# A change to a kernel

A Trainium2 kernel in raw Bass. Each change is traced through the code before it is run; then its result is given, and at the end why.

## The inputs

From the reference program:

~~~python
D_MODEL = 1024
BATCH = 1
SEQ = 128
DEPTH = 1
DEC_BATCH = 1
DEC_SEQ = 1024
PAST_LEN = 128
GRID_W = 64
RWKV_HEADS = 8
RWKV_HEAD_DIM = 64
RWKV_WIDTH = RWKV_HEADS * RWKV_HEAD_DIM
DECAY_LORA = 64
ICLR_LORA = 64
GATE_LORA = 128
N_DIRS = 2
FOURIER_GROUPS = 4
FOURIER_GROUP_DIM = 128
FOURIER_WIDTH = FOURIER_GROUPS * FOURIER_GROUP_DIM
N_BRANCHES = 2
D_FF = 2816
N_MOD = 9
NORM_EPS = 1e-6
GN_EPS = 64e-5
OFF_WD = 3 * RWKV_WIDTH
OFF_AD = OFF_WD + N_DIRS * DECAY_LORA
OFF_GD = OFF_AD + N_DIRS * ICLR_LORA
OFF_F = OFF_GD + GATE_LORA
OFF_GATE = OFF_F + FOURIER_WIDTH
PROJ_W = OFF_GATE + N_BRANCHES * D_MODEL
kernel_name = "hybrid_rwkv7_fnet_macaron_diffusion_step"
_drawn_inputs = setup_inputs
def setup_inputs(seed: int = 0) -> dict:
    key = jax.random.key(seed)
    ks = iter(jax.random.split(key, 40))
    nrm = lambda shape, s: jax.random.normal(next(ks), shape, jnp.float32) * s
    L, D = DEPTH, D_MODEL
    st_shape = (DEC_BATCH, DEPTH, RWKV_HEADS, RWKV_HEAD_DIM, RWKV_HEAD_DIM)
    conv = nrm((L, 3, 3 * RWKV_WIDTH), 0.2)
    conv = conv.at[:, 1].add(1.0)
    return {
        "x_prompt": nrm((BATCH, SEQ, D), 1.0),
        "x_sample": nrm((DEC_BATCH, DEC_SEQ, D), 1.0),
        "state_rwkv_fwd": nrm(st_shape, 0.5),
        "state_rwkv_bwd": nrm(st_shape, 0.5),
        "c": nrm((DEC_BATCH, D), 1.0),
        "c_ctx": nrm((D,), 1.0),
        "ada_w": nrm((L, D, N_MOD * D), 0.5 * D ** -0.5),
        "ada_b": nrm((L, N_MOD * D), 0.01),
        "norm_w": 1.0 + nrm((L, 3, D), 0.02),
        "ffn1_w13": nrm((L, D, 2 * D_FF), D ** -0.5),
        "ffn1_w2": nrm((L, D_FF, D), D_FF ** -0.5),
        "ffn2_w13": nrm((L, D, 2 * D_FF), D ** -0.5),
        "ffn2_w2": nrm((L, D_FF, D), D_FF ** -0.5),
        "w_in": nrm((L, D, PROJ_W), D ** -0.5),
        "gate_b": nrm((L, N_BRANCHES, D), 0.1),
        "conv_rkv": conv,
        "w0": nrm((L, N_DIRS, RWKV_WIDTH), 2.0) - 2.0,
        "w_up": nrm((L, N_DIRS, DECAY_LORA, RWKV_WIDTH), 0.5 * DECAY_LORA ** -0.5),
        "a0": nrm((L, N_DIRS, RWKV_WIDTH), 0.5),
        "a_up": nrm((L, N_DIRS, ICLR_LORA, RWKV_WIDTH), 0.5 * ICLR_LORA ** -0.5),
        "g_up": nrm((L, GATE_LORA, RWKV_WIDTH), GATE_LORA ** -0.5),
        "k_k": 0.85 + nrm((L, RWKV_WIDTH), 0.1),
        "k_a": 1.0 + nrm((L, RWKV_WIDTH), 0.1),
        "r_k": nrm((L, RWKV_HEADS, RWKV_HEAD_DIM), 0.1),
        "lnx_w": 1.0 + nrm((L, RWKV_WIDTH), 0.02),
        "lnx_b": nrm((L, RWKV_WIDTH), 0.02),
        "w_o_rwkv": nrm((L, RWKV_WIDTH, D), RWKV_WIDTH ** -0.5),
        "w_fourier": nrm((L, FOURIER_WIDTH, D), FOURIER_WIDTH ** -0.5),
        "w_out": nrm((L, D, D), D ** -0.5),
        "final_norm": 1.0 + nrm((D,), 0.02),
    }
def setup_inputs(seed=0):
    import zlib
    import numpy as np
    out = dict(_drawn_inputs(seed))
    spreads = {}
    factors = {'state_rwkv_fwd': 8.0,
     'state_rwkv_bwd': 8.0,
     'gate_b': 7.455,
     'lnx_w': 8.0,
     'lnx_b': 8.0,
     'final_norm': 2.932}
    for name, (base, spread) in spreads.items():
        noise = np.random.default_rng([zlib.crc32(name.encode()), seed]).standard_normal(out[name].shape)
        drawn = base * np.exp(spread * noise) if base else spread * noise
        out[name] = __import__('jax').numpy.asarray(drawn.astype(out[name].dtype))
    for name, factor in factors.items():
        out[name] = (out[name] * factor).astype(out[name].dtype)
    return out
~~~

## The kernel

This version passes the check below. Parts that the changes do not touch are left out, as marked.

~~~python
from contextlib import ExitStack, contextmanager
import numpy as np
import concourse.bass as bass
from concourse import mybir
ALU = mybir.AluOpType
ACT = mybir.ActivationFunctionType
F32 = mybir.dt.float32
F32R = mybir.dt.float32r
P = 128
D = 1024
KT = D // P
T_CTX = 128
T_LAT = 1024
T = T_CTX + T_LAT
CH = 384
NC = T // CH
F_TILES = 2816 // P
HEADS, HD = 8, 64
W = HEADS * HD
CT = W // P
# ... lines 21 to 29 left out
J_END = 35
# ... lines 31 to 34 left out
for _name, _n in (("ada_b", 72), ("norm_w", 24), ("final_norm", 8), ("gate_b", 16), ("conv", 36),
                  ("w0", 8), ("a0", 8), ("k_k", 4), ("k_a", 4), ("r_k", 4), ("lnx_w", 4),
# ... lines 37 to 42 left out
class Kit:
    def __init__(self, nc, ctx, dram):
# ... lines 45 to 50 left out
        self.gate = self.resident("gate", [P, 3, KT, 2])
        self.ones = self.resident("ones", [P, P])
        self.eps = self.resident("eps", [P, 2])
# ... lines 54 to 56 left out
    def sem(self, name):
        s = self.nc.alloc_semaphore(name)
        self.stage_sems.append(s)
        return s
# ... lines 61 to 66 left out
    def col(self, name, i=0, n=1):
        a = PACK[name][0]
        return self.vec[:, a + i:a + i + n]
# ... lines 70 to 76 left out
def run(nc, parts):
    with nc.Block() as block:
        @block.sync
        def _(sp):
            for part in parts:
                part.sync(sp)
        @block.scalar
        def _(act):
            for part in parts:
                part.scalar(act)
        @block.vector
        def _(dve):
            for part in parts:
                part.vector(dve)
        @block.gpsimd
        def _(pool):
            for part in parts:
                part.gpsimd(pool)
        @block.tensor
        def _(pe):
            for part in parts:
                part.tensor(pe)
class Roots:
    SQ = 3
    def __init__(self, kit, ctx, tag, prev, banks, n_inv):
        self.kit, self.nc, self.prev, self.banks, self.n_inv = kit, kit.nc, prev, banks, n_inv
        buf = lambda name, shape: ctx.enter_context(kit.nc.sbuf_tensor(f"{name}_{tag}", shape, F32))
        self.sq = buf("square", [P, 2, self.SQ, CH])
# ... lines 105 to 114 left out
    def square(self, eng, owner, c, i):
# ... lines 116 to 136 left out
    def root(self, act, c):
        act.wait_ge(self.stat_done, KT * (c + 1))
        self.nc.scalar.activation(self.inv[:, c % self.n_inv], self.kit.banks[self.banks[c]][:, 0:CH], ACT.Sqrt,
                                  scale=1.0 / D, bias=self.kit.eps[:, 0:1]).then_inc(self.rms_ready, 1)
# ... lines 141 to 145 left out
class Following(Roots):
# ... lines 147 to 150 left out
        buf = lambda name, shape: ctx.enter_context(kit.nc.sbuf_tensor(f"{name}_n{n}", shape, F32))
# ... lines 152 to 160 left out
    def affine(self, c, k, cond):
# ... lines 162 to 216 left out
    def high(self, act, m):
        c, k = divmod(m, KT)
        act.wait_ge(self.xn_ready, m + 1)
        for cond, a, b in segments(c):
            scale, shift = self.affine(c, k, cond)
# ... lines 222 to 224 left out
        if m % 2 == 0:
            self.full_free(act, m)
            for cond, a, b in segments(c):
                scale, shift = self.affine(c, k, cond)
# ... lines 229 to 231 left out
    def scalar(self, act, first_high):
        for i in range(4):
            self.square(act, 0, 0, i)
        act.wait_ge(self.prev.g_ready, self.prev.pairs * 6)
        first_high()
        self.root(act, 0)
        for i in range(3):
            self.square(act, 0, 1, i)
        for m in range(3):
            self.high(act, m)
        self.square(act, 0, 1, 3)
        for m in range(3, 6):
            self.high(act, m)
        self.root(act, 1)
        self.square(act, 0, 2, 0)
        self.square(act, 0, 2, 1)
        self.high(act, 6)
        self.square(act, 0, 2, 2)
        self.high(act, 7)
        self.square(act, 0, 2, 3)
        for m in range(KT, NC * KT):
            if m == KT + 3:
                act.wait_ge(self.xn_ready, KT)
                self.root(act, 2)
            self.high(act, m)
    def odd_full(self, pool, m):
# ... lines 258 to 260 left out
        for cond, a, b in segments(c):
            ins = self.nc.gpsimd.tensor_scalar(self.full[m % DEEP][:, a:b], self.xn[m % DEEP][:, a:b],
                                               *self.affine(c, k, cond), ALU.mult, ALU.add)
        ins.then_inc(self.full_ready[1], 1)
    def pool(self, pool):
        for i in range(4):
            self.square(pool, 1, 0, i)
        for i in range(3):
            self.square(pool, 1, 1, i)
        for m in range(NC * KT):
# ... lines 271 to 274 left out
            if m == 1:
                self.square(pool, 1, 1, 3)
            if m in (3, 5, 6, 7):
                self.square(pool, 1, 2, (3, 5, 6, 7).index(m))
    def tensor(self, pe):
        self.stats(pe, 2)
class Opening:
# ... lines 282 to 288 left out
    def __init__(self, kit, ctx, scratch, tag):
        nc = kit.nc
        self.nc = nc
        with ExitStack() as before:
            self.first = before.enter_context(nc.sbuf_tensor("ada_first", [P, 2, 4, 2, D], F32))
# ... lines 294 to 298 left out
        self.kit, self.n, self.h_hi, self.h_lo = kit, 0, h_hi, h_lo
        buf = lambda name, shape: scratch.enter_context(nc.sbuf_tensor(f"{name}_n0", shape, F32))
        self.sq = buf("square", [P, 3, 2, CH])
# ... lines 302 to 316 left out
        self.S = {q: kit.sem(q) for q in names}
# ... lines 318 to 335 left out
        kit = self.kit
# ... lines 337 to 412 left out
    def scalar(self, act, split_weights):
        nc, kit, S = self.nc, self.kit, self.S
# ... lines 415 to 421 left out
        def root(c):
            act.wait_ge(self.stat_done, KT * (c + 1))
            nc.scalar.activation(self.inv[:, c], kit.banks[4 + c][:, 0:CH], ACT.Sqrt, scale=1.0 / D,
                                 bias=kit.eps[:, 0:1]).then_inc(self.rms_ready, 1)
# ... lines 426 to 428 left out
        for c in range(NC):
            root(c)
# ... lines 431 to 443 left out
    def pool(self, pool):
        nc, kit, S = self.nc, self.kit, self.S
        nc.gpsimd.memset(self.cs[:], 0.0).then_inc(S["cond_cleared"], 1)
        nc.gpsimd.memset(kit.ones[:], 1.0).then_inc(S["ones_ready"], 1)
        nc.gpsimd.memset(kit.eps[:, 0:1], NORM_EPS).then_inc(S["ones_ready"], 1)
        nc.gpsimd.memset(kit.eps[:, 1:2], GN_EPS).then_inc(S["ones_ready"], 1)
# ... lines 450 to 479 left out
        S = self.S
# ... lines 481 to 502 left out
        nc, kit = self.nc, self.kit
# ... lines 504 to 508 left out
    def gates(self, n, ready):
        kit = self.kit
        self.nc.vector.tensor_scalar(kit.gate[:, n], kit.mod[:, 3 * n + 2], 1.0 if n == 1 else 0.5, None, ALU.mult)\
# ... lines 512 to 525 left out
        nc, kit, S = self.nc, self.kit, self.S
# ... lines 527 to 556 left out
def hidden_stage(kit, tag, tiles, ku, w_up, w_down, norm, moving, combine, gate, prev=None, after=None):
# ... lines 558 to 571 left out
    part = Part()
    part.tiles, part.pairs, part.up_done, part.x_added, part.g_ready, part.w_ready = \
        tiles, pairs, up_done, x_added, g_ready, w_ready
    with ExitStack() as ctx:
        buf = lambda name, shape, dt=F32: ctx.enter_context(nc.sbuf_tensor(f"{name}_{tag}", shape, dt))
# ... lines 577 to 638 left out
        def scalar(act):
            def high(q, f, slot, pair, first):
# ... lines 641 to 647 left out
            def step(i, par, c, early, last):
# ... lines 649 to 658 left out
                for q, ahead in SPLITS[par, c]:
                    if not (last and par + ahead == 2):
                        high(q, i * 2 + (par + ahead), (par + ahead) % 2, i, early and par + ahead < 2)
            def first_weights():
                for q in "ab":
                    high(q, 0, 0, 0, True)
# ... lines 665 to 687 left out
        def vector(dve):
            def add_to_x(i, c, d):
                dve.wait_ge(down_done, i * 24 + (c * 8 + d + 1))
                for cond, a, b in segments(c):
                    xs = kit.x[:, d, c * CH + a:c * CH + b]
                    ins = nc.vector.scalar_tensor_tensor(xs, kit.banks[4 + d % 4][:, a:b],
                                                         kit.gate[:, gate, d, cond:cond + 1], xs,
# ... lines 695 to 745 left out
            part.follow.beside_vector(dve, lambda c, d: add_to_x(pairs - 1, c, d))
# ... lines 747 to 764 left out
        def tensor(pe):
# ... lines 766 to 791 left out
            def down(i, c, first=False, stats=None):
# ... lines 793 to 795 left out
                for d in range(KT):
# ... lines 797 to 804 left out
                    if d == 3 and stats is not None:
                        part.follow.stats(pe, stats)
# ... lines 807 to 830 left out
    part.engines(sync, scalar, vector, gpsimd, tensor)
    if prev:
        prev.follow = norm_part
    return part
# ... lines 835 to 846 left out
def ffn(kit, tag, n, w13, w2, prev=None):
# ... lines 848 to 855 left out
class Constants:
    def __init__(self, kit, ctx):
        self.squares = ctx.enter_context(kit.nc.sbuf_tensor("squares", [P, 2, P], F32))
        self.ident, self.pair_ones = self.squares[:, 0], self.squares[:, 1]
# ... lines 860 to 864 left out
def projection(kit, mix, x_saved, cst, kd_sum, streams, v_back, g_last, prev):
# ... lines 866 to 876 left out
    S = {q: kit.sem("wo_" + q) for q in names}
# ... lines 878 to 883 left out
    part = lambda c: slice(c * CH, (c + 1) * CH)
# ... lines 885 to 891 left out
    with ExitStack() as ctx:
        buf = lambda name, shape, dt=F32: ctx.enter_context(nc.sbuf_tensor(name, shape, dt))
# ... lines 894 to 910 left out
        def sync(sp):
# ... lines 912 to 915 left out
            for dst, src in ((cst.squares, "squares"), (lora_w, "lora_up")):
# ... lines 917 to 919 left out
            def load_keys(kc):
# ... lines 921 to 923 left out
                sp.dma_start(kk[:, kc % 2], mix[CT + kc]).then_inc(kk_in[kc % 2], 16)
# ... lines 925 to 931 left out
            for p in range(J_END):
# ... lines 933 to 936 left out
                if conv_index(p) is not None:
                    sp.wait_ge(conv_done, conv_index(p) + 1)
                    sp.dma_start(mix[j][:, 0:T_CTX], row[:, par, 1:T_CTX + 1]).then_inc(row_stored[par], 16)
                    sp.dma_start(mix[j][:, T_CTX:T], row[:, par, T_CTX + 3:T + 3]).then_inc(row_stored[par], 16)
                else:
# ... lines 942 to 948 left out
                    sp.dma_start(mix[j], row[:, par, 0:T]).then_inc(row_stored[par], 16)
# ... lines 950 to 953 left out
                if p == 3:
                    rows_stored(2)
                    for m in range(2):
                        for d in range(2):
                            sp.dma_start(lora[LORA * m:LORA * (m + 1), d], mix[J_WD + m][LORA * d:LORA * (d + 1)])\
# ... lines 959 to 965 left out
                if w == 0:
# ... lines 967 to 972 left out
                    sp.dma_start(k_row, mix[CT + ct]).then_inc(S["k_in"], 16)
                    if ct + 1 < CT:
                        load_keys(ct + 1)
                if w == 3:
# ... lines 977 to 982 left out
                    sp.dma_start(r_row, mix[ct]).then_inc(S["r_in"], 16)
# ... lines 984 to 991 left out
        def scalar(act):
            def high(p, first=False):
# ... lines 994 to 997 left out
            def first_weights():
                high(0, True)
                high(1, True)
            norm.scalar(act, first_weights)
            def learning(ct, d, c):
# ... lines 1003 to 1006 left out
                for m, (dst, name, ready) in enumerate(((rates[:, d], "w0", "lam_ready"), (learn[:, d], "a0", "a_ready"))):
                    act.wait_ge(S["lora_done"], 2 * n + m + 1)
                    src, bias = bank[6 + m], kit.col(name, d * CT + ct)
                    if d == 0:
                        ins = nc.scalar.activation(dst[:, part(c)], src[:, 0:CH], ACT.Sigmoid, bias=bias)
# ... lines 1012 to 1019 left out
            def kept(ct, d):
                act.wait_ge(S["a_ready"], 6 * ct + (3 if d else 6))
                nc.scalar.activation(keep[:, d], learn[:, d], ACT.Identity, scale=kit.col("k_a", ct),
                                     bias=cst.one_minus_ka[:, ct:ct + 1]).then_inc(S["tka_ready"], 1)
# ... lines 1024 to 1032 left out
            def square(kc):
# ... lines 1034 to 1037 left out
            def root(kc, c):
                act.wait_ge(S["kk_summed"], kc * NC + c + 1)
                nc.scalar.activation(sq[:, part(c)], bank[6 + c % 2][:, 0:CH], ACT.Sqrt).then_inc(S["kk_rooted"], 1)
            for p in range(J_END):
# ... lines 1042 to 1047 left out
                for c in range(NC):
# ... lines 1049 to 1057 left out
                    elif j in (J_WD, J_AD, J_GD):
                        func = {J_WD: ACT.Tanh, J_AD: ACT.Copy, J_GD: ACT.Sigmoid}[j]
                        ins = nc.scalar.activation(row[:, par, part(c)], src[:, 0:CH], func)
# ... lines 1061 to 1068 left out
                    else:
                        ins = nc.scalar.activation(row[:, par, part(c)], src[:, 0:CH], ACT.Sigmoid,
                                                   bias=kit.col("gate_b", j - J_GATE))
                    ins.then_inc(evicted, 1)
                    if c == 0 and 2 <= p + 1 < J_END:
                        high(p + 1)
                    if (p, c) == (W_AT - 2, 0):
                        square(0)
                    if (p, c) == (W_AT - 1, 0):
                        root(0, 0)
                        root(0, 1)
                    if (p, c) == (W_AT - 1, 2):
                        root(0, 2)
                    if w is None:
                        continue
                    if w == 1:
                        if c == 0:
                            kept(ct, 1)
                        if c == 1 and ct + 1 < CT:
                            square(ct + 1)
                    if w == 2:
                        if c == 0:
                            kept(ct, 0)
                        if c == 2 and ct + 1 < CT:
                            root(ct + 1, 0)
                            root(ct + 1, 1)
                    if w == 3 and c == 1:
                        if ct + 1 < CT:
                            root(ct + 1, 2)
# ... lines 1098 to 1108 left out
        def vector(dve):
# ... lines 1110 to 1113 left out
            nc.vector.tensor_scalar(cst.one_minus_ka[:], kit.col("k_a", 0, CT), -1.0, 1.0,
# ... lines 1115 to 1117 left out
            def convolve(p):
# ... lines 1119 to 1125 left out
                nc.vector.tensor_scalar(out, padded[:, par, 0:T + 2], kit.col("conv", j), None, ALU.mult)\
                    .then_inc(tap_done, 1)
                for t in (1, 2):
                    dve.wait_ge(tap_done, q * 2 + t)
                    ins = nc.vector.scalar_tensor_tensor(out, padded[:, par, t:T + 2 + t], kit.col("conv", 12 * t + j),
                                                         out, ALU.mult, ALU.add)
                    ins.then_inc(tap_done if t == 1 else conv_done, 1)
            def scale(kc):
                dve.wait_ge(kk_in[kc % 2], 16 * (kc // 2 + 1))
                nc.vector.tensor_scalar(kk[:, kc % 2], kk[:, kc % 2], kit.col("k_k", kc), None, ALU.mult)\
                    .then_inc(S["kk_scaled"], 1)
            def divide(kc, chunks=range(NC)):
                for c in chunks:
                    m, v = kc * NC + c + 1, sq[:, part(c)]
# ... lines 1140 to 1144 left out
                    nc.vector.tensor_tensor(kk[:, kc % 2, part(c)], kk[:, kc % 2, part(c)], v, ALU.mult)\
# ... lines 1146 to 1254 left out
        def tensor(pe):
            norm.tensor(pe)
            def lora_up(ct, d, c):
# ... lines 1258 to 1263 left out
                for m, ready in enumerate(("lam_ready", "a_ready")):
                    pe.wait_ge(S[ready], n)
                    rows = slice(LORA * m, LORA * (m + 1))
                    nc.tensor.matmul(bank[6 + m][:, 0:CH], lora_w[rows, d, ct * P:(ct + 1) * P], lora[rows, d, part(c)],
                                     start=True, stop=True).then_inc(S["lora_done"], 1)
            def sums(kc, c):
# ... lines 1270 to 1274 left out
                nc.tensor.matmul(bank[6 + c % 2][:, 0:CH], cst.pair_ones, sq[:, part(c)], start=True, stop=True)\
                    .then_inc(S["kk_summed"], 1)
            def product(p, c):
# ... lines 1278 to 1284 left out
                for k in range(KT):
                    cols, toks = slice(k * P, (k + 1) * P), part(c)
# ... lines 1287 to 1295 left out
            for p in range(2, J_END):
                for c in range(NC):
# ... lines 1298 to 1302 left out
                    if w == 2 and c < 2 and ct + 1 < CT:
                        sums(ct + 1, c)
                    if w == 3 and c == 1 and ct + 1 < CT:
                        sums(ct + 1, 2)
                    if p == W_AT - 1:
                        if c == 0:
                            pe.wait_ge(const_loaded, 32)
                            sums(0, 0)
                            sums(0, 1)
                        if c == 2:
                            sums(0, 2)
# ... lines 1314 to 1322 left out
def scans(kit, cst, streams, v_rows, n_blocks, x_blocks, o, g_last, states_in, states_out, prev):
# ... lines 1324 to 1330 left out
    S = {q: kit.sem("sc_" + q) for q in names}
# ... lines 1332 to 1340 left out
    with ExitStack() as ctx:
        buf = lambda name, shape, dt=F32: ctx.enter_context(nc.sbuf_tensor("sc_" + name, shape, dt))
# ... lines 1343 to 1654 left out
        def tensor(pe):
# ... lines 1656 to 1682 left out
            def turn_values(n):
# ... lines 1684 to 1690 left out
                for ct in range(CT):
                    ins = nc.tensor.transpose(bank[7][:, ct * P:(ct + 1) * P], vs[:, n % BKV, ct], cst.ident)
                ins.then_inc(S["full7"], 1)
            def turn_keys(n, c):
                fill7(n, f"kb{c}")
                for ct in range(CT):
                    ins = nc.tensor.transpose(bank[7][:, ct * P:(ct + 1) * P],
                                              bk[:, n % BKV, ct, 2 * c:2 * c + 2].rearrange("p q t -> p (q t)"), cst.ident)
                ins.then_inc(S["full7"], 1)
            def turn_a(n):
# ... lines 1701 to 1703 left out
                for ct in range(CT):
                    ins = nc.tensor.transpose(bank[4][:, ct * P:(ct + 1) * P], ar[:, n % AR, 0, ct], cst.ident)
# ... lines 1706 to 1757 left out
                return ins
            for m in slots:
                n, k = m + 1, m + 4
                if live(k):
                    within(k, 0)
                if live(m):
                    correct(m, 0)
                if n == 0:
                    pe.wait_ge(S["preset"], 7)
                if live(n):
                    pe.wait_ge(x_in[n % 2], 128 * (n // 2 + 1))
                    pe.wait_ge(S["n45_ready"], 2 * n + 1)
                    if n:
                        fill6(n, "q4")
                    fill7(n, "y")
                    for ct, e, h in heads:
                        q_done = next_to(n, 0, xy16[:, n % 2, 1], h, False)
                        y_done = before_chunk(n, h, ct, e)
                    q_done.then_inc(S["full6"], 1)
                    y_done.then_inc(S["full7"], 1)
                if live(m):
                    for ct, e, h in heads:
                        read_out(m, 0, ct, e)
                    write(m, 0)
                    outputs(m, 0)
                if live(k):
                    within(k, 1)
                if live(n):
                    inverses_of_32(n)
                if live(m):
                    correct(m, 1)
                if live(n):
                    turn_a(n)
                    fill6(n, "q5")
                    pe.wait_ge(S["n45_ready"], 2 * n + 2)
                    fill7(n, "kb0")
                for ct, e, h in heads:
                    if live(n):
                        q_done = next_to(n, 1, y_wide, h, True)
                    if live(m):
                        read_out(m, 1, ct, e)
                if live(n):
                    q_done.then_inc(S["full6"], 1)
                if live(m):
                    write(m, 1)
                    outputs(m, 1)
                if live(n):
                    turn_keys(n, 0)
                    fill6(n, "x64")
                    for h in range(HEADS):
                        for c in range(2):
                            ins = product(bank[6], q_plus, x_wide, h, 1 - c, c)
                    ins.then_inc(S["full6"], 1)
                    turn_keys(n, 1)
                    pe.wait_ge(S["a_out"], n + 1)
                    pe.wait_ge(S["free6"], f6(n, "x64"))
                    for ct, e, h in heads:
                        for c in range(2):
                            ins = mm(bank[4 + c][half(e), ct * CK:(ct + 1) * CK], a_tall[half(c), ct, e],
                                     x_wide[half(c), h], start=True, stop=True)
                            if h == HEADS - 1:
                                ins.then_inc(S["wa_done"], 1)
                if live(m + 2):
                    turn_values(m + 2)
                if live(n):
                    if n:
                        pe.wait_ge(S["u_act"], 2 * n)
                        pe.wait_ge(S["u_dve"], 2 * n)
                    for ct, e, h in heads:
                        for c in range(2):
                            ins = mm(bank[e][half(c), ct * HD:(ct + 1) * HD], x_wide[half(c), h], y[half(c), h],
                                     start=(ct == 0), stop=False, skip_group_check=True)
                    ins.then_inc(S["wy_done"], 1)
    part = Part()
    part.engines(sync, scalar, vector, gpsimd, tensor)
    return part
def head_norm(kit, cst, mix, o, kd_sum, o_hi, o_lo, waves):
    nc = kit.nc
    s = {q: kit.sem("hn_" + q) for q in (
        "loaded", "mean_done", "centered", "rk_ones", "rk_ready", "squared", "var_done", "rooted", "inverted", "scaled",
# ... lines 1838 to 1849 stand in the diff
        bank = lambda m, q: kit.banks[4 * (m % 2) + q][:, 0:CH]
        waves_bank = lambda u: kit.banks[4 * (u % 2) + 3]
        def skewed(stages):
            for t in range(steps + max(lag for lag, _ in stages)):
                for lag, piece in stages:
                    if 0 <= t - lag < steps:
# ... lines 1856 to 1867 stand in the diff
            sp.dma_start(waves.dft[:], kit.dram["dft_latents"]).then_inc(s["dft_in"], 16)
        def tensor(pe):
            def sums(m):
                if m >= 2:
                    pe.wait_ge(s["rooted"], m - 1)
                nc.tensor.matmul(bank(m, 0), cst.pair_ones, at(o, m), start=True, stop=True).then_inc(s["mean_done"], 1)
            def variance(m):
# ... lines 1875 to 1881 stand in the diff
                nc.tensor.matmul(bank(m, 1), rk_ones[:, ct_of(m)], at(kd_sum, m), start=True, stop=True)\
                    .then_inc(s["bonus_done"], 1)
            def gate(m):
                if m >= 2:
                    pe.wait_ge(s["gated"], m - 1)
                elif m == 0:
                    pe.wait_ge(s["loaded"], 32)
                nc.tensor.matmul(bank(m, 2), g_up[:, ct_of(m) * P:(ct_of(m) + 1) * P], gd[:, part(m)],
                                 start=True, stop=True).then_inc(s["gate_done"], 1)
            def channels(u):
                if u >= 11:
                    return
                pe.wait_ge(s["f_in"], 32)
                if u >= 2:
                    pe.wait_ge(s["g_ready"], u - 1)
                out = waves_bank(u)
                if u < 2:
                    for q in range(2):
                        ins = nc.tensor.matmul(out[:, q * 2 * FD:(q + 1) * 2 * FD], f[:, 2 * u + q, 0:T_CTX], cs[:],
                                               start=True, stop=True)
                for q in range(FG):
                    if u == 2:
                        ins = nc.tensor.matmul(out[0:2, q * FD:(q + 1) * FD], f[:, q, T_CTX:T_CTX + 512:256], cs[:, 0:FD],
                                               start=True, stop=True)
                    if u > 2:
                        i, odd = (u - 3) % 4, (u - 3) // 4
                        ins = nc.tensor.matmul(out[:, q * FD:(q + 1) * FD],
# ... lines 1909 to 1915 stand in the diff
                act.wait_ge(s["rk_ready"], m + 1)
                nc.scalar.activation(at(r, m), at(o, m), ACT.Square).then_inc(s["squared"], 1)
            def root(m):
                act.wait_ge(s["var_done"], m + 1)
                nc.scalar.activation(at(r, m), bank(m, 0), ACT.Sqrt, scale=1.0 / HD, bias=kit.eps[:, 1:2])\
                    .then_inc(s["rooted"], 1)
            def affine(m):
                act.wait_ge(s["scaled"], m + 1)
                nc.scalar.activation(at(r, m), at(o, m), ACT.Identity, scale=kit.col("lnx_w", ct_of(m)),
                                     bias=kit.col("lnx_b", ct_of(m))).then_inc(s["affine"], 1)
            def high(m):
                act.wait_ge(s["gated"], m + 1)
                nc.scalar.activation(at(o_hi, m), at(o, m), ACT.Copy).then_inc(s["hi_ready"], 1)
            def channels(u):
                if u >= 11:
                    return
                act.wait_ge(s["g_done"], u + 1)
                src = waves_bank(u)
                if u < 2:
                    for q in range(2):
                        ins = nc.scalar.activation(waves.g_ctx[:, :, 2 * u + q], src[:, q * 2 * FD:(q + 1) * 2 * FD]
                                                   .rearrange("p (a t) -> p a t", a=2), ACT.Copy)
                elif u == 2:
                    ins = nc.scalar.activation(waves.g_left[0:2, :], src[0:2, :], ACT.Copy)
# ... lines 1940 to 1946 stand in the diff
                nc.vector.scalar_tensor_tensor(at(o, m), bank(m, 0), -1.0 / HD, at(o, m), ALU.mult, ALU.add)\
                    .then_inc(s["centered"], 1)
            def normed(m):
                dve.wait_ge(s["rooted"], m + 1)
                nc.vector.reciprocal(at(kd_sum, m), at(r, m)).then_inc(s["inverted"], 1)
                dve.wait_ge(s["inverted"], m + 1)
                nc.vector.tensor_tensor(at(o, m), at(o, m), at(kd_sum, m), ALU.mult).then_inc(s["scaled"], 1)
            def bonus(m):
                dve.wait_ge(s["bonus_done"], m + 1)
                dve.wait_ge(v_loaded[ct_of(m)], 16)
                nc.vector.tensor_tensor(at(v, m), bank(m, 1), at(v, m), ALU.mult).then_inc(s["bonus_v"], 1)
            def gated(m):
                dve.wait_ge(s["with_bonus"], m + 1)
                dve.wait_ge(s["gate_done"], m + 1)
# ... lines 1961 to 1972 stand in the diff
                nc.gpsimd.tensor_tensor(at(v, m), at(v, m), at(r, m), ALU.add).then_inc(s["with_bonus"], 1)
            def low(m):
                pool.wait_ge(s["hi_ready"], m + 1)
                nc.gpsimd.tensor_tensor(at(o_lo, m), at(o, m), at(o_hi, m).bitcast(F32), ALU.subtract)\
                    .then_inc(s["lo_ready"], 1)
            skewed([(0, weighted), (2, with_bonus), (3, low)])
    part_of = Part()
    part_of.engines(sync, scalar, vector, gpsimd, tensor)
    part_of.s, part_of.steps = s, steps
    return part_of
class Waves:
    def __init__(self, kit, before):
        nc = kit.nc
        buf = lambda name, shape: before.enter_context(nc.sbuf_tensor(name, shape, F32))
        self.g = buf("fo_g", [P, 8, FG * FD])
        self.g_ctx, self.g_left = buf("fo_g_ctx", [P, 2, FG, FD]), buf("fo_g_left", [P, FG * FD])
    def matrices(self, kit, ctx):
        with ExitStack() as before:
            self.dft = before.enter_context(kit.nc.sbuf_tensor("fo_dft", [P, DFT_W], F32))
        self.dft_lo = ctx.enter_context(kit.nc.sbuf_tensor("fo_dft_lo", [P, DFT_LEFT], F32R))
        ctx.enter_context(kit.nc.sbuf_tensor("fo_dft_rest", [P, DFT_W - DFT_LEFT], F32))
        self.dft_ctx = ctx.enter_context(kit.nc.sbuf_tensor("fo_dft_ctx", [P, 2, T_CTX], F32))
def fourier(kit, waves, f_hi, f_lo, x_saved, prev):
    nc = kit.nc
    s = {q: kit.sem("fo_" + q) for q in (
        "ctx_done", "ctx_ready", "hi", "lo", "left_hi", "left_lo", "done", "odd_ready", "whole", "out_hi", "out_lo",
        "ctx_hi", "ctx_lo", "x_in")}
    with ExitStack() as ctx:
        buf = lambda name, shape, dt=F32: ctx.enter_context(nc.sbuf_tensor(name, shape, dt))
        dft, dft_lo, g, g_left = waves.dft, waves.dft_lo, waves.g, waves.g_left
        dft_hi, left_rows = buf("fo_dft_hi", [P, DFT_LEFT], F32R), buf("fo_left_rows", [P, 512], F32R)
        g_hi, g_lo = buf("fo_g_hi", [P, 8, FG * FD], F32R), buf("fo_g_lo", [P, 8, FG * FD], F32R)
        left_hi, left_lo = buf("fo_left_hi", [P, FG * FD], F32R), buf("fo_left_lo", [P, FG * FD], F32R)
        ctx_out = buf("fo_ctx_out", [P, FG * T_CTX])
        odd, whole = buf("fo_odd", [P, 2, 512]), buf("fo_whole", [P, 2, T_LAT])
        bank = kit.banks
        ORDER = [4, 5, 6, 7, 0, 1, 2, 3]
        cols = lambda i: slice(512 * i, 512 * i + 512)
        by_group = lambda v: v.rearrange("p (g t) -> p g t", g=FG)
        def sync(sp):
            sp.wait_ge(prev.s["lo_ready"], prev.steps)
            for k in range(KT):
                sp.dma_start(kit.x[:, k], x_saved[k]).then_inc(s["x_in"], 16)
        def tensor(pe):
            pe.wait_ge(prev.s["dft_in"], 32)
            pe.wait_ge(prev.s["g_ready"], 11)
            for q in range(FG):
                for p in range(2):
                    ins = nc.tensor.matmul(bank[3][:, q * P:(q + 1) * P], waves.g_ctx[:, p, q], waves.dft_ctx[:, p],
                                           start=(p == 0), stop=(p == 1))
            ins.then_inc(s["ctx_done"], 1)
            for q in (0, 3, 1, 2):
                extra, ch = bank[4 + q][:, 0:512:256], slice(q * FD, (q + 1) * FD)
                if q < 3:
                    pe.wait_ge(prev.s[("rooted", "bonus_v", "gated")[q]], prev.steps)
                for i in range(4):
                    at = DFT_EXTRA + 2 * i
                    nc.tensor.matmul(extra, g[:, i, ch], dft[:, at:at + 2], start=(i == 0), stop=False, skip_group_check=True)
                nc.tensor.matmul(extra, waves.g_left[0:2, ch], dft[0:2, DFT_LEFT:DFT_EXTRA:256], start=False, stop=False,
                                 skip_group_check=True)
            for q in range(FG):
                ch = slice(q * FD, (q + 1) * FD)
                if q == 3:
                    pe.wait_ge(s["ctx_ready"], 1)
                for n, i in enumerate(ORDER):
                    if q == 0:
                        pe.wait_ge(s["lo"], 2 * n + 2)
                    out = bank[q if i < 4 else 4 + q]
                    for m, (w, v) in enumerate(((g_lo, dft_hi), (g_hi, dft_lo), (g_hi, dft_hi))):
                        nc.tensor.matmul(out[:], w[:, i, ch], v[:, cols(i)], start=(n == 4 and m == 0), stop=(n == 3 and m == 2),
                                         skip_group_check=True)
                if q == 0:
                    pe.wait_ge(s["left_lo"], 1)
                for w in (left_lo, left_hi):
                    ins = nc.tensor.matmul(bank[q][:], w[0:2, ch], left_rows[0:2, :], start=False, stop=(w is left_hi),
                                           skip_group_check=True)
                ins.then_inc(s["done"], 1)
        def scalar(act):
            copy = lambda out, src: nc.scalar.activation(out, src, ACT.Copy)
            act.wait_ge(prev.s["dft_in"], 32)
# ... lines 2053 to 2111 left out
    part = Part()
    part.engines(sync, scalar, vector, gpsimd, tensor)
    part.s, part.before = s, prev.s
    return part
class Merge:
    on_pool = True
    def __init__(self, kit, mix):
        self.kit, self.nc, self.mix = kit, kit.nc, mix
# ... lines 2120 to 2124 left out
    def load(self, sp, f, slot, first, g32_ready):
        if not first:
            self.kit.hold(sp, g32_ready, f * 3 - 3)
        for b in range(2):
            sp.dma_start(self.gates[:, slot, b], self.mix[f + (J_GATE + KT * b)]).then_inc(self.loaded[slot], 16)
# ... lines 2130 to 2148 left out
def merge(kit, mix, halves, after):
    return hidden_stage(kit, "merge", KT, CT, (kit.dram["w_rwkv"], kit.dram["w_fourier"]), kit.dram["w_out"],
                 None, halves, Merge(kit, mix), 1, after=after)
def final_norm(kit, out, prev):
    nc = kit.nc
    scaled, stored = kit.sem("fn_scaled"), kit.sem("fn_stored")
    with ExitStack() as ctx:
# ... lines 2156 to 2158 left out
        def scale(dve, m):
            c, k = divmod(m, KT)
            nc.vector.scalar_tensor_tensor(at(y, k, c), at(kit.x, k, c), kit.col("final_norm", k), norm.inv[:, c],
# ... lines 2162 to 2179 left out
        def scalar(act):
            for c in range(NC):
                for i in range(4):
                    norm.square(act, 0, c, i)
                norm.root(act, c)
# ... lines 2185 to 2189 left out
        def gpsimd(pool):
            for c in range(NC):
                for i in range(4):
                    norm.square(pool, 1, c, i)
# ... lines 2194 to 2199 left out
def program(nc, dram, y_out, states_out):
    scratch = lambda name, shape, dt=F32: nc.dram_tensor(name, shape, dt).ap()
    mix, x_saved = scratch("mix", (J_END, P, T)), scratch("x_saved", (KT, P, T))
# ... lines 2203 to 2205 left out
    with ExitStack() as ctx:
        kit = Kit(nc, ctx, dram)
        mixer = ExitStack()
        with ExitStack() as decays:
            with kit.stage():
                first = ffn(kit, "ffn1", 0, "ffn1_w13", "ffn1_w2")
                cst = Constants(kit, mixer)
                o, kd_sum = kit.x[:, 0:CT], kit.x[:, CT:KT]
                g_last = decays.enter_context(nc.sbuf_tensor("g_last", [P, 2, CT, T // CK], F32))
                second = projection(kit, mix, x_saved, cst, kd_sum, streams, v_back, g_last, first)
                third = scans(kit, cst, streams, (mix[2 * CT:3 * CT], v_back), n_blocks, x_blocks, o, g_last,
# ... lines 2217 to 2224 left out
        with kit.stage():
            with ExitStack() as ctx_fourier:
                waves.matrices(kit, ctx_fourier)
                of_heads = head_norm(kit, cst, mix, o, kd_sum, *halves[0], waves)
                mixed = fourier(kit, waves, *halves[1], x_saved, of_heads)
            merged = merge(kit, mix, halves, mixed)
# ... lines 2231 to 2269 left out
def kernel(x_prompt, x_sample, state_rwkv_fwd, state_rwkv_bwd, c, c_ctx, ada_w, ada_b, norm_w, ffn1_w13, ffn1_w2,
           ffn2_w13, ffn2_w2, w_in, gate_b, conv_rkv, w0, w_up, a0, a_up, g_up, k_k, k_a, r_k, lnx_w, lnx_b,
# ... lines 2272 to 2275 left out
    vectors = dict(ada_b=ada_b, norm_w=norm_w, final_norm=final_norm, gate_b=gate_b, conv=conv_rkv, w0=w0, a0=a0,
                   k_k=k_k, k_a=k_a, r_k=r_k, lnx_w=lnx_w, lnx_b=lnx_b)
    rows = [a(vectors[n]).reshape(-1, P) for n in PACK if n != "c"] + [a(c_ctx).reshape(-1, P), a(c).reshape(-1, P)]
    features, context, latents = dft_arrays()
    pair_ones = np.kron(np.eye(2, dtype=np.float32), np.ones((HD, HD), np.float32))
# ... lines 2281 to 2285 left out
    arrays = {
# ... lines 2287 to 2297 left out
        "masks": mask_array(), "reset": reset_array(), "squares": np.stack([np.eye(P, dtype=np.float32), pair_ones], 1),
# ... lines 2299 to 2311 left out
~~~

## The check

Each version is built for the chip and then run in the instruction-level simulator with its race detector on. The run must end, and the outputs must be finite and agree with the reference within bounds. A version can fail by a data race, a semaphore race, a deadlock, NaN or inf, wrong values, a read of memory that it has not written, or a refusal by the build. The simulator fills memory that was never written with NaN and refuses most reads of bytes that still belong to an earlier tile.

## Change 1, to the kernel above

~~~diff
--- before.py
+++ after.py
@@ -1838,12 +1838,14 @@
         "affine", "bonus_done", "bonus_v", "with_bonus", "gate_done", "gated", "hi_ready", "lo_ready",
         "f_in", "dft_in", "g_done", "g_ready")}
     r_loaded, v_loaded = ([kit.sem(f"hn_{q}_loaded{ct}") for ct in range(CT)] for q in "rv")
+    r_first = [kit.sem(f"hn_r_first{c}") for c in range(NC)]
     with ExitStack() as ctx:
         buf = lambda name, shape, dt=F32: ctx.enter_context(nc.sbuf_tensor(name, shape, dt))
         r, v = buf("hn_r", [P, CT, T]), buf("hn_v", [P, CT, T])
         gd, g_up = buf("hn_gd", [P, T]), buf("hn_g_up", [P, W])
         rk_ones = buf("hn_rk_ones", [P, CT, P])
         f, cs = buf("fo_f", [P, FG, T]), buf("fo_cs", [P, 2 * FD])
+        one_root = buf("hn_one_root", [P, 1])
         steps = CT * NC
         ct_of, part = (lambda m: m // NC), (lambda m: slice(m % NC * CH, m % NC * CH + CH))
         at = lambda a, m: a[:, ct_of(m), part(m)]
@@ -1856,12 +1858,16 @@
                         piece(t - lag)
         def sync(sp):
             for ct in range(CT):
-                sp.dma_start(r[:, ct], mix[ct]).then_inc(r_loaded[ct], 16)
+                if ct == 0:
+                    for c in range(NC):
+                        sp.dma_start(r[:, 0, part(c)], mix[0][:, part(c)]).then_inc(r_first[c], 16)
+                else:
+                    sp.dma_start(r[:, ct], mix[ct]).then_inc(r_loaded[ct], 16)
+                sp.dma_start(v[:, ct], mix[2 * CT + ct]).then_inc(v_loaded[ct], 16)
                 if ct == 0:
                     sp.dma_start(g_up[:], kit.dram["g_up"]).then_inc(s["loaded"], 16)
                     sp.dma_start(gd[:], mix[J_GD]).then_inc(s["loaded"], 16)
-                sp.dma_start(v[:, ct], mix[2 * CT + ct]).then_inc(v_loaded[ct], 16)
-                if ct == 0:
+                if ct == 1:
                     sp.dma_start(cs[:], kit.dram["dft_features"]).then_inc(s["f_in"], 16)
                     sp.dma_start(f[:], mix[J_F:J_GATE].rearrange("c p t -> p c t")).then_inc(s["f_in"], 16)
             sp.dma_start(waves.dft_ctx[:], kit.dram["dft_context"]).then_inc(s["dft_in"], 16)
@@ -1875,7 +1881,7 @@
                 pe.wait_ge(s["squared"], m + 1)
                 nc.tensor.matmul(bank(m, 0), cst.pair_ones, at(r, m), start=True, stop=True).then_inc(s["var_done"], 1)
             def bonus(m):
-                pe.wait_ge(s["rk_ones"], CT)
+                pe.wait_ge(s["rk_ones"], ct_of(m) + 1)
                 pe.wait_ge(s["rk_ready"], m + 1)
                 if m >= 2:
                     pe.wait_ge(s["bonus_v"], m - 1)
@@ -1909,7 +1915,7 @@
                                                f[:, q, T_CTX + 512 * (1 - odd):][:, i * P:(i + 1) * P],
                                                cs[:, odd * FD:(odd + 1) * FD], start=True, stop=True)
                 ins.then_inc(s["g_done"], 1)
-            skewed([(0, sums), (1, bonus), (1, variance), (2, gate), (2, channels)])
+            skewed([(0, sums), (1, variance), (1, bonus), (2, gate), (4, channels)])
         def scalar(act):
             def square(m):
                 act.wait_ge(s["centered"], m + 1)
@@ -1940,7 +1946,8 @@
                 else:
                     ins = nc.scalar.activation(waves.g[:, u - 3], src[:], ACT.Copy)
                 ins.then_inc(s["g_ready"], 1)
-            skewed([(0, square), (1, root), (2, channels), (2, affine), (3, high)])
+            nc.scalar.activation(one_root[:], kit.eps[:, 0:1], ACT.Sqrt)
+            skewed([(0, square), (1, root), (2, affine), (3, high), (4, channels)])
         def vector(dve):
             def center(m):
                 dve.wait_ge(s["mean_done"], m + 1)
@@ -1961,12 +1968,12 @@
                 nc.vector.tensor_tensor(at(o, m), bank(m, 2), at(v, m), ALU.mult).then_inc(s["gated"], 1)
             skewed([(0, center), (2, bonus), (3, gated), (1, normed)])
         def gpsimd(pool):
-            for ct in range(CT):
-                nc.gpsimd.tensor_scalar(rk_ones[:, ct], cst.pair_ones, kit.col("r_k", ct), None, ALU.mult)\
-                    .then_inc(s["rk_ones"], 1)
             def weighted(m):
-                pool.wait_ge(r_loaded[ct_of(m)], 16)
+                pool.wait_ge(r_loaded[ct_of(m)] if ct_of(m) else r_first[m], 16)
                 nc.gpsimd.tensor_tensor(at(kd_sum, m), at(r, m), at(kd_sum, m), ALU.mult).then_inc(s["rk_ready"], 1)
+                if m % NC == 0:
+                    nc.gpsimd.tensor_scalar(rk_ones[:, ct_of(m)], cst.pair_ones, kit.col("r_k", ct_of(m)), None, ALU.mult)\
+                        .then_inc(s["rk_ones"], 1)
             def with_bonus(m):
                 pool.wait_ge(s["affine"], m + 1)
                 pool.wait_ge(s["bonus_v"], m + 1)
~~~

### Trace

1. The hunks, in order.
- Setup: adds `r_first`, three semaphores, and `one_root`, [P, 1] in SBUF.
- `sync`: row 0 of `r` arrives as three 384-column DMAs on `r_first[c]`. `v[:, ct]` is issued before `g_up` and `gd`. `cs` and `f` move to `ct == 1`.
- PE `bonus`: the `rk_ones` wait becomes `ct_of(m) + 1`.
- PE order: `variance` now precedes `bonus` at lag 1, and `channels` moves to lag 4.
- ACT: a Sqrt into `one_root` comes first, and `channels` moves to lag 4, last.
- Pool: the `rk_ones` products move behind `weighted(0)`, `(3)`, `(6)`, `(9)`, and `weighted` waits on `r_first[m]` for row 0.

2. Split load of `r`. `part(c)` is 0:384, 384:768 and 768:1152, which covers T = 1152. `weighted(0..2)` waits on `r_first[0..2]` for 16, one DMA per semaphore, so a full count means all data landed. `weighted(3)` waits on `r_loaded[1]`. Nothing printed waits on `r_loaded[0]`, which is no longer raised. The other users of `at(r, m)` come behind: `square` waits on `rk_ready` m+1. Each element has a writer and a matching wait.

3. Reordered loads. `loaded` gets 16 + 16, and `gate(0)` waits for 32. `f_in` gets 16 + 16, and `channels` waits for 32. Each pair of DMAs is awaited only at the full total, so mixed partial counts cannot satisfy a wait early. `v_loaded[ct]` has one DMA each. The new issue order on SP changes latency only.

4. `rk_ones` by row. Pool runs `weighted(0)`, then product 0 (`rk_ones` = 1). PE `bonus(0..2)` waits for 1, `bonus(3..5)` for 2, and `bonus(9..11)` for 4. The product for row 1 follows `weighted(3)`, whose only wait is a DMA. Before it Pool runs up to `with_bonus(0)` at t = 2, which needs `affine` 1 and `bonus_v` 1; those need only row 0. No cycle arises there, and `low` at lag 3 needs `hi_ready`, also of older items.

5. `channels` at lag 4 on both engines. The loop now runs t = 0..15. t = 4 gives u = 0, t = 14 gives u = 10, and t = 15 gives u = 11, which returns. Banks are 3 and 7 by parity, while `bank(m, q)` with q = 0..2 uses 0,1,2 and 4,5,6, so they are disjoint. At u >= 2 the wait is `g_ready` u-1, from ACT's `channels(u-2)` two steps earlier. At t = 4 PE's `sums(4)` needs `rooted` 3, meaning `root(2)`, which ACT issues at t = 3. ACT at t = 4 ends in `channels(0)`, whose `g_done` PE issues at its own t = 4. Both streams progress.

6. `one_root`. ACT reads `kit.eps[:, 0:1]`, which an earlier stage set by Pool memset, and writes four bytes per partition that no printed line reads. It carries no increment, but ACT is a strict FIFO and many later ACT increments follow it. The buffer sits after `cs`, and a buffer of `fourier` may cover it; that is a much later write, and its waits fall partly in omitted lines. The space growth is tiny.

7. PE order of `variance` and `bonus`. Which waits used to ride on the old order? `bonus(m)` is `nc.tensor.matmul(bank(m, 1), rk_ones[:, ct_of(m)], at(kd_sum, m), ...)`, a read of `kd_sum` chunk m. DVE `normed(m)` writes the same chunk: `nc.vector.reciprocal(at(kd_sum, m), at(r, m))`, after only `dve.wait_ge(s["rooted"], m + 1)`. `rooted` comes from `root(m)`, which waits on `var_done` m+1, raised by `variance(m)`.

8. In the old order `bonus(m)` was issued before `variance(m)`. The Trainium skill's TensorE page states that matmuls start and complete in program order, so `var_done` m+1 implied that `bonus(m)` had finished reading. In the new order `variance(m)` comes first, so `var_done` m+1 says nothing about `bonus(m)`.

9. Could another wait order them? DVE runs `skewed([(0, center), (2, bonus), (3, gated), (1, normed)])`. Trip m = 0, t = 1: `center(1)` waits on `mean_done` 2, raised by `sums(1)`. PE at t = 1 issues `sums(1)`, `variance(0)`, `bonus(0)`, so that is also before `bonus(0)`. Then `normed(0)` waits on `rooted` 1. DVE waits on `bonus_done` 1 only in its `bonus(0)` at t = 2, after `normed(0)`.
Middle trip m = 5, t = 6: `center(6)` needs `sums(6)`; DVE `bonus(4)` needs `bonus_done` 5, which covers items 0..4; `gated(3)` needs `gate_done` 4 and `with_bonus` 4. Then `normed(5)` writes `kd_sum` chunk 5. PE at t = 6 has `sums(6)`, `variance(5)`, then `bonus(5)`, whose completion nothing demands.
Last trip m = 11, t = 12: DVE `bonus(10)` needs `bonus_done` 11, not 12. The gap is the same.

10. Could ACT close it indirectly? At t = m+1 ACT runs `square(m+1)`, which waits on `centered` and `rk_ready`, then `root(m)`, which waits on `var_done`. `affine(m-1)` comes after `root(m)`, and neither it nor `high` waits on `bonus_done`. The `rk_ready` wait orders Pool's `kd_sum` product with both engines, but not PE's read with DVE's write. A write-after-read on `kd_sum` (in `kit.x[:, CT:KT]`) is left unordered for all twelve m.

11. Other effects of the swap. `variance(m)` writes `bank(m, 0)` after `squared` m+1, which follows `centered` m+1, DVE's read of that bank. `bonus(m)` writes `bank(m, 1)` after `bonus_v` m-1. Both PSUM reuses are covered.

12. Forecast. No printed change makes a wait unreachable or an operand illegal, and no read lacks its writer. The finding is the DVE reciprocal overwriting `kd_sum` chunk m with no path from the PE `bonus(m)` read. Timing may often let the matmul finish during `root(m)`, so values could come out right, but the accesses are unordered on every trip and the race detector should report `kd_sum` from m = 0.

Verdict before the run: it fails with a data race (chance of passing: 4 in 100).

### Result

The version failed with a data race.

~~~text
RaceCondition: Single-core race (core 0)
WRITE(x) without proper synchronization with prior op READ(x) which is PE instruction #11584, but this WRITE is only synchronized with PE instructions through #11583.
Prior Instruction I-18070 :  PE Matmult wait:S[hn_rk_ready]>=1 out=[dt.float32@bank1_set:[[512, 128], [1, 384]]] in=[dt.float32@x_set+4608:[[9216, 128], [1, 384]], dt.float32@hn_rk_ones_set:[[512, 128], [1, 128]]] start_tensor_calc=True stop_tensor_calc=True tile_size=(128, 128) tile_position=(0, 0)  update:S[hn_bonus_done]++1
Current Instruction I-16577 : DVE Reciprocal wait:S[hn_rooted]>=1 out=[dt.float32@x_set+4608:[[9216, 128], [1, 384]]] in=[dt.float32@hn_r_set:[[4608, 128], [1, 384]]]  update:S[hn_inverted]++1
~~~

## Trying a fix

Steps 7 to 9 already found this: PE #11584 is `bonus(0)` reading `x_set+4608`, chunk 0 of `kd_sum`. DVE `normed(0)` overwrites it, synchronized only through #11583, `variance(0)`. A `bonus_done` wait in `normed` supplies the order and keeps `variance` first, for all twelve m.

~~~diff
--- before.py
+++ after.py
@@ -1956,4 +1956,5 @@
             def normed(m):
                 dve.wait_ge(s["rooted"], m + 1)
+                dve.wait_ge(s["bonus_done"], m + 1)
                 nc.vector.reciprocal(at(kd_sum, m), at(r, m)).then_inc(s["inverted"], 1)
                 dve.wait_ge(s["inverted"], m + 1)
~~~

`bonus_done` m+1 means that PE `bonus(m)` has read its chunk. That matmul needs at most `bonus_v` m-1, raised by DVE `bonus(m-2)` one round before `normed(m)`, and Pool's products need nothing from `normed(m)`, so no cycle forms. Only PE raises `bonus_done`, in order. The remaining risk is a fault the first one hid: `channels` now ends later, and omitted `fourier` lines may write over `f`, `cs` or `one_root` on waits that no longer cover them. Chance of passing: 83 in 100.

The patched version passed the check.

The run confirms that a `bonus_done` wait in `normed` orders the `kd_sum` overwrite behind PE's read; the patched version was not run on a chip. The patch cures the fault and keeps every hunk. It rules out the overlap of the `reciprocal` with `bonus(m)`, which was the fault itself, and makes the same wait in DVE's `bonus(m)` redundant. The forecast's worry about `fourier` guessed at left-out lines. No hunk is proven alone.

## Why change 1 failed

The deciding rule is that a wait covers its increment and what the same engine finished before it, and nothing issued behind it. It comes from the code's waits and from the completion order that step 8 cites. Before the change `bonus(m)` stood ahead of `variance(m)`, so `rooted` protected the chunk as well.

On a chip, engines are ordered by semaphores alone, so the reciprocal may overwrite `kd_sum` under the matmul. The Sqrt between them may usually hide this; not run.

The trace in hindsight. Steps 7 to 10 decided it and hold: step 7 found the shared `kd_sum` chunk, step 8 what the old order had implied, and steps 9 and 10 that no `bonus_done` or ACT wait fills the gap.

Step 6 rested partly on left-out lines for what later covers `one_root`. The patched version keeps `one_root`, the split `r` load, the row-wise `rk_ones`, `variance` ahead of `bonus` and the lag-4 `channels`, so the check accepts those together. Step 12's timing remark was not run.

To carry over. When two instructions on one engine are swapped, list what each one's increment implied about the other, and check every wait in other engines that relied on it, above all one that precedes an overwrite of an operand the other reads.
